# A change to a kernel

A Trainium2 kernel in raw Bass. Each change is traced through the code before it is run; then its result is given, and at the end why.

## The inputs

From the reference program:

~~~python
D_MODEL = 2048
BATCH = 1
SEQ = 256
DEPTH = 1
MIX_WIDTH = D_MODEL
DIFF_WIDTH = MIX_WIDTH // 2
MLA_WIDTH = MIX_WIDTH - DIFF_WIDTH
DH_DIFF = 64
DV_DIFF = 2 * DH_DIFF
H_DIFF = DIFF_WIDTH // DV_DIFF
QK_NOPE = 128
QK_ROPE = 64
QK_HEAD = QK_NOPE + QK_ROPE
V_MLA = 128
H_MLA = MLA_WIDTH // V_MLA
Q_LORA = 512
KV_LORA = 256
ROPE_THETA = 10000.0
D_FF = ((8 * D_MODEL + 3 * 256 - 1) // (3 * 256)) * 256
REL_BUCKETS = 32
REL_MAX_DIST = 128
Q_BLOCK = 128
EPS = 1e-6
Q_DIFF_COLS = H_DIFF * 2 * DH_DIFF
K_DIFF_COLS = H_DIFF * 2 * DH_DIFF
V_DIFF_COLS = H_DIFF * DV_DIFF
IN_COLS = Q_DIFF_COLS + K_DIFF_COLS + V_DIFF_COLS + Q_LORA + KV_LORA + QK_ROPE
N_MEM = 256
BRANCH_W = 1024
N_BRANCH = 3
CHUNK = 128
SG_GROUPS = 8
SG_GROUP_W = BRANCH_W // SG_GROUPS
SSM_GROUP_W = 16
SSM_GROUPS = BRANCH_W // SSM_GROUP_W
SSM_STATE = 64
XA_HEADS = 4
XA_HEAD_DIM = BRANCH_W // XA_HEADS
N_IN = 7 * BRANCH_W + N_BRANCH * D_MODEL
DT_MIN = 1e-3
DT_MAX = 1e-1
EIG_CLIP = 1e-4
def setup_inputs(seed=0):
    out = dict(first_inputs(seed))
    for name, value in second_inputs(seed + 1).items():
        if name != "x":
            out[name + "_2"] = value
    return out
def setup_inputs(seed=0):
    import zlib
    import numpy as np
    out = dict(_drawn_inputs(seed))
    spreads = {}
    factors = {'g_norm1': 8.0,
     'g_q_diff': 8.0,
     'g_k_diff': 8.0,
     'lambda_vecs': 8.0,
     'g_subln': 23.774,
     'g_q_a': 8.0,
     'g_kv_a': 8.0,
     'g_q_mla': 8.0,
     'g_k_mla': 8.0,
     'g_norm2': 7.068,
     'mem_norm_g_2': 41.711,
     'sg_ln_g_2': 42.456,
     'sg_ln_b_2': 64.0,
     'ssm_a_re_2': 64.0,
     'ssm_a_im_2': 26.352,
     'ssm_log_dt_2': 27.616,
     'ssm_b_re_2': 35.032,
     'ssm_b_im_2': 37.008,
     'ssm_c_re_2': 36.416,
     'ssm_c_im_2': 37.72,
     'glu_w_2': 27.0,
     'glu_b_2': 64.0,
     'pre_norm_g_2': 4.963,
     'post_norm_g_2': 8.0,
     'sg_w_2': 2.723,
     'sg_b_2': 8.0,
     'ssm_d_2': 8.0}
    for name, (base, spread) in spreads.items():
        noise = np.random.default_rng([zlib.crc32(name.encode()), seed]).standard_normal(out[name].shape)
        drawn = base * np.exp(spread * noise) if base else spread * noise
        out[name] = __import__('jax').numpy.asarray(drawn.astype(out[name].dtype))
    for name, factor in factors.items():
        out[name] = (out[name] * factor).astype(out[name].dtype)
    return out
~~~

## The kernel

This version passes the check below. Parts that the changes do not touch are left out, as marked.

~~~python
from contextlib import ExitStack, contextmanager
import numpy as np
import concourse.bass as bass
from concourse import mybir
F32 = mybir.dt.float32
F32R = mybir.dt.float32r
ALU = mybir.AluOpType
ACT = mybir.ActivationFunctionType
AXX = mybir.AxisListType.X
P = 128
SEQ = 256
TT = SEQ // P
D = 2048
KD = D // P
W = 512
# ... lines 16 to 19 left out
BW = 1024
IN2 = 7 * BW + 3 * D
SLOTS = 4
RING = 4
AW = 2 * W
LAMBDA_INIT = 0.2
# ... lines 26 to 40 left out
SMALL_DMAS = 8
S0 = "gggg"
# ... lines 43 to 46 left out
IN_ORDER = (6, 7, 0, 1, 2, 3, 4, 5)
G8 = "gggggggg"
B2 = "bbg" * 8
B7 = "gbgbgbgbgbgbgbg"
N0 = "gbgbgbgbgbgbgg"
D_EVEN = "gbgbgbgbgbgbgbgb"
D_FIRST = "ggggggggbbbbbbbb"
D_LATE = "ggggbbgbbgbbgbbg"
RING_AGAIN = (8, 9)
BY_RING = 7
QUARTERS = 4
TAU = 64
# ... lines 59 to 65 stand in the diff
          "a0", "a1", "a2", "a3", "read2", "x0", "x1", "x2", "x3", "read3", "y00", "y01", "y10", "y11", "b0", "b1", "b2", "b3",
          "m0", "m1", "m2", "m3", "m4", "m5", "m6", "m7"])
TILE = {name: k for k, name in enumerate(TILES)}
# ... lines 69 to 71 left out
class Place:
    SERIES = ("raw", "ring", "fold", "unit", "block", "chunk", "ada", "head", "norm", "tanh", "high", "link")
    def __init__(self, engine, name, link):
        self.engine, self.name, self.sem = engine, name, link
        self.n = dict.fromkeys(self.SERIES, 0)
        self.i, self.per = None, {}
    def at(self, series, ahead=0):
        v = self.n[series] + ahead
        return v if self.i is None or not self.per.get(series) else self.i * self.per[series] + v
    def step(self, series, k=1):
        self.n[series] += k
    def slot(self, series, slots):
        assert self.i is None or self.per.get(series, 0) % slots == 0
        return self.n[series] % slots
    def behind(self, start, u):
        return start + u - self.n["unit"]
    def landed(self):
        v = 16 * (self.n["raw"] // SLOTS + 1)
        return v if self.i is None else self.i * (16 * self.per["raw"] // SLOTS) + v
    def link(self, ins):
        ins.then_inc(self.sem, 1)
        self.step("link")
        self.engine.wait_ge(self.sem, self.at("link"))
    @contextmanager
    def loop(self, key, count, **per):
        if self.sem is not None:
            per["link"] = LINKS.get((self.name, key), 0)
        before = dict(self.n)
# ... lines 100 to 108 left out
def build(nc, t, out):
    ctx = ExitStack()
    with ctx:
        def sb(name, shape, dt=F32, stack=ctx):
            return stack.enter_context(nc.sbuf_tensor(name, shape, dt))
        def sem(name):
            return ctx.enter_context(nc.semaphore(name))
        sb("front", [P, 96])
        raw = sb("raw", [P, SLOTS, 2, W])
        w_hi = sb("w_hi", [P, SLOTS, 2, W], F32R)
        w_lo = sb("w_lo", [P, SLOTS, 2, W], F32R)
        x_hi = sb("x_hi", [P, KD, SEQ], F32R)
        x_lo = sb("x_lo", [P, KD, SEQ], F32R)
        kv_mem = sb("kv_mem", [P, 4096])
        mem_kT = kv_mem[:, 0:2048].rearrange("p (k t) -> p k t", t=SEQ)
        mem_v = kv_mem[:, 2048:4096].rearrange("p (a n) -> p a n", a=TT)
# ... lines 125 to 127 left out
        ident = sb("ident", [P, P])
# ... lines 129 to 133 left out
        mod_cols = sb("mod_cols", [P, 4, KD])
        comb = sb("comb", [P, 3, KD])
# ... lines 136 to 138 left out
        stats = sb("stats", [P, 12, TT])
        head_stats = sb("head_stats", [P, 64])
        lam = sb("lam", [P, 8])
# ... lines 142 to 152 left out
        def col(name, k=0, n=1):
            at = ROWS[name][0] + k
            return cols[:, at:at + n]
        with ExitStack() as ph:
# ... lines 157 to 164 stand in the diff
            lv_rows = sb("lv_rows", [P, 4, 64], stack=ph)
            rb_rows = sb("rb_rows", [32, HD], stack=ph)
            rb_wide = sb("rb_wide", [32, P], stack=ph)
            onehot = sb("onehot", [32, W], stack=ph)
            rb_line = sb("rb_line", [P, W], stack=ph)
# ... lines 170 to 234 left out
        wide_c = [prep[:, (4 + k) * BW:(5 + k) * BW] for k in range(2)]
        sgw = prep[:, BW:2 * BW].rearrange("p (g n) -> p g n", n=P)
# ... lines 237 to 239 left out
        psum = ctx.enter_context(nc.psum_tensor("psum", [P, 8, W], F32))
        line_dram = nc.dram_tensor("rel_line", (HD, P, W), F32, kind="Internal").ap()
        x1_dram = nc.dram_tensor("x1_kept", (P, TT * D), F32, kind="Internal").ap()
# ... lines 243 to 248 stand in the diff
        tile_free = [sem("tile0_free"), sem("tile1_free")]
        chunks_turned, chunks_high, chunks_taken = sem("chunks_turned"), sem("chunks_high"), sem("chunks_taken")
        ada_summed, ada_taken = sem("ada_summed"), sem("ada_taken")
        norm_asked, norm_given = sem("norm_asked"), sem("norm_given")
# ... lines 253 to 255 left out
        rows_in, mem_in, x_in, small_in, gate_b_in = (sem(n) for n in ("rows_in", "mem_in", "x_in", "small_in", "gate_b_in"))
        consts_set, c_tanh = sem("consts_set"), sem("c_tanh")
        mem_scaled, x_scaled, comb_set = sem("mem_scaled"), sem("x_scaled"), sem("comb_set")
        line_summed, line_set, line_out, bias_in = (sem(n) for n in ("line_summed", "line_set", "line_out", "bias_in"))
        heads_spread = sem("heads_spread")
        lam_dots, lam_exp = sem("lam_dots"), sem("lam_exp")
# ... lines 262 to 276 left out
        y_summed, y_squared, y_poly, y_tanh, y_set = (sem("y_" + n) for n in ("summed", "squared", "poly", "tanh", "set"))
# ... lines 278 to 282 left out
        def tok_view(x):
            return x.rearrange("(a p) n -> p a n", p=P)
        def pair(p):
            return psum[:, 2 * p:2 * p + 2, :]
        block = ctx.enter_context(nc.Block())
        @block.sync
        def _(sp):
            pl = Place(sp, "sp", None)
            views = {n: rows_view(t[n]) for n in (
                "w_ada", "w_in", "w_q_b", "w_kv_b", "w_out", "w_gate", "w_up", "w_down", "xa_wk", "xa_wv",
                "w_in_2", "glu_w", "w_branch", "w_out_2")}
            def walk(name, k, c, width=W):
# ... lines 295 to 300 stand in the diff
                    if kind == "b":
                        s = pl.slot("ring", RING)
                        sp.wait_ge(ring_used, pl.at("ring", 1))
                        sp.dma_start(ring[:, s, :], views["w_ada"][:, k, c:c + AW]).then_inc(ring_landed[s], 16)
                        pl.step("ring")
# ... lines 306 to 312 stand in the diff
                        pl.step("fold")
                    else:
                        name, k, c, width = next(src)
                        sp.dma_start(raw[:, s, :, 0:width], views[name][:, k:k + 2, bass.ds(c, width)]).then_inc(landed[s], 16)
                    pl.step("raw")
            def first_weights():
                for name, c in (("xa_wk", 0), ("xa_wv", 0), ("xa_wk", W), ("xa_wv", W)):
                    for k in range(0, KD, 2):
                        yield name, k, c, W
                for b in IN_ORDER:
# ... lines 323 to 333 stand in the diff
            load(A4)
            for b in range(3):
                load(C_Q[b], walk("w_q_b", 0, b * W, W))
            for b in range(4):
                load("g", walk("w_kv_b", 0, b * W, W))
            load(A8)
            for b in range(4):
                if b == 0:
                    load(D_FIRST[:8], walk("w_out", 0, 0, W))
                    sp.wait_ge(head_done, 2 + 16)
# ... lines 344 to 375 left out
            with pl.loop("w_out_2", 2, raw=16) as i:
                load(S0 + S0, walk("w_out_2", 0, i * 2 * W, W))
                load(S0 + S0, walk("w_out_2", 0, i * 2 * W + W, W))
            for a in range(TT):
                for h in range(2):
                    sp.wait_ge(out_set, 2 * a + h + 1)
                    sp.dma_start(tok_view(out)[:, a, h * BW:(h + 1) * BW], out_t[:, a, h * BW:(h + 1) * BW]).then_inc(stored, 16)
            sp.wait_ge(stored, 16 * 2 * TT)
        @block.tensor
# ... lines 385 to 391 stand in the diff
            pe.sem_inc(chunks_taken, 2)
            pe.sem_inc(ada_taken, 1)
            pe.sem_inc(head_done, 2)
            pe.sem_inc(tanh_used, 1)
            def turn(srcs, rows=P):
                bank = 4 + pl.slot("chunk", 2)
                pe.wait_ge(chunks_taken, pl.at("chunk", 1))
                for j, src in enumerate(srcs):
                    r = src.shape[0]
                    last = pe.transpose(psum[0:src.shape[1], bank, j * P:j * P + r], src, ident[0:r, 0:r])
                last.then_inc(chunks_turned, 1)
                pl.step("chunk")
            def turn_all(x, tiles):
                for k in range(0, tiles, 2):
                    turn([x[:, a, (k + j) * P:(k + j + 1) * P] for j in range(2) for a in range(TT)])
            def operand_ready():
                pe.wait_ge(chunks_taken, pl.at("chunk", 2))
            def banks_free():
                operand_ready()
                pe.wait_ge(pair_taken[0], (pl.n["block"] + 1) // 2 + 1)
                pe.wait_ge(pair_taken[1], pl.n["block"] // 2 + 1)
            state = {}
            def begin(hi, lo, tile, units, width=W):
                state.update(hi=hi, lo=lo, tile=tile, u=0, units=units, width=width)
            def multiply(seg):
                for kind in seg:
                    if kind != "g":
                        pl.step("fold")
                        pl.step("ring" if kind == "b" else "raw")
                        continue
                    pl.step("raw")
                    b, u, units, width = pl.slot("block", 2), state["u"], state["units"], state["width"]
                    if u == 0:
                        pe.wait_ge(pair_taken[b], pl.at("block", 0) // 2 + 1 if pl.i is None else taken_value(b))
                    pe.wait_ge(raw_used, pl.at("raw", SLOTS))
                    s = pl.slot("unit", SLOTS)
                    for a in range(TT):
                        for kk in range(2):
                            k = state["tile"] + 2 * u + kk
                            cut = slice(a * P, (a + 1) * P)
                            for n, (x, w) in enumerate(((state["hi"], w_hi), (state["lo"], w_hi), (state["hi"], w_lo))):
                                last = pe.matmul(pair(b)[:, a, 0:width], x[:, k, cut], w[:, s, kk, 0:width],
                                                 start=(u == 0 and kk == 0 and n == 0),
                                                 stop=(u == units - 1 and kk == 1 and n == 2))
                    last.then_inc(units_multiplied, 1)
                    pl.step("unit")
                    state["u"] += 1
                    if state["u"] == units:
                        pl.step("block")
            def taken_value(b):
                return pl.i * (pl.per["block"] // 2) + (pl.n["block"] // 2 + 1)
            def sum_ada():
                g = pl.n["ada"]
                if g < BY_RING:
                    pe.wait_ge(ring_used, RING + KD * (g + 1))
                elif g in RING_AGAIN:
                    pe.wait_ge(ring_used, RING + KD * (g + 1 - RING_AGAIN[0] + BY_RING))
                else:
                    pe.wait_ge(raw_used, pl.at("raw", SLOTS))
                pe.wait_ge(ada_taken, pl.at("ada", 1))
                at = sums_of(g)
                if g // 2 in (2, 5):
                    for j in range(2):
                        last = pe.matmul(psum[:, 6 + j, :], ones[:, :], at[:, j * W:(j + 1) * W], start=True, stop=True)
                else:
                    for j in range(8):
# ... lines 458 to 480 stand in the diff
                for u in range(8):
# ... lines 482 to 510 stand in the diff
                pe.wait_ge(chunks_taken, pl.at("chunk", 1))
                for j, k in enumerate((18, 8, 13, 20, 21)):
                    last = pe.transpose(psum[:, bank, j * 32:(j + 1) * 32], sm[:, k, :], ident[0:32, 0:32])
                last.then_inc(chunks_turned, 1)
                pl.step("chunk")
# ... lines 516 to 519 left out
            for n in range(1, 8):
                begin(x_hi, x_lo, 0, 8, in_width(IN_ORDER[n]))
                seg = B7 if n < 7 else G8
# ... lines 523 to 538 left out
            def turn_first():
                pe.wait_ge(ada_taken, pl.at("ada", 1))
                pe.wait_ge(chunks_taken, pl.at("chunk", 2))
# ... lines 542 to 546 left out
            def score_first():
                for s, bank in enumerate((0, 5)):
                    pe.wait_ge(head_taken, s + 1)
                    if s == 0:
                        pe.wait_ge(pair_taken[0], (pl.n["block"] + 1) // 2 + 1)
# ... lines 552 to 611 left out
            pe.wait_ge(pair_taken[0], (pl.n["block"] + 1) // 2 + 1)
            pe.wait_ge(chunks_taken, pl.at("chunk", 2))
            pe.wait_ge(head_max, 2)
            turn_diff(2)
            pe.wait_ge(pair_taken[1], pl.n["block"] // 2 + 1)
# ... lines 617 to 829 left out
            pe.wait_ge(chunks_taken, pl.at("chunk", 1))
# ... lines 831 to 847 left out
            pe.wait_ge(tile_free[0], TILE["B2"] // 2 + 1)
# ... lines 849 to 961 left out
        def _(act):
            pl = Place(act, "act", act_link)
            act.dma_start(ident[:, :], t["ident"]).then_inc(c_in, 16)
            for name, source in WIDE_ROWS.items():
# ... lines 966 to 973 stand in the diff
                        s, r = pl.slot("unit", SLOTS), pl.slot("raw", SLOTS)
                        act.wait_ge(landed[r], pl.landed())
                        act.wait_ge(units_multiplied, pl.at("unit", 1))
                        act.activation(w_hi[:, s, :, 0:width], raw[:, r, :, 0:width], ACT.Copy).then_inc(hi_ready, 1)
                        pl.step("unit")
                    pl.step("raw")
            def high(hi, scales=None, shifts=None, bank=None):
                c = pl.slot("chunk", 2)
                act.wait_ge(chunks_turned, pl.at("chunk", 1))
                if bank is None:
                    bank = 4 + c
                else:
                    act.wait_ge(chunks_taken, pl.at("chunk", 1))
                if scales is None:
                    src = psum[:, bank, :]
                else:
# ... lines 990 to 993 left out
                    src = turned[:, c, :]
                act.activation(hi, src.rearrange("p (k t) -> p k t", t=SEQ), ACT.Copy).then_inc(chunks_high, 1)
                pl.step("chunk")
            def high_all(hi, tiles, scale=None, shift=None):
                for k in range(0, tiles, 2):
                    high(hi[:, k:k + 2, :], scale and [scale(k), scale(k + 1)], shift and [shift(k), shift(k + 1)])
            def high_and_split(hi, kinds, scale=None, shift=None):
                for k in range(0, KD, 2):
                    high(hi[:, k:k + 2, :], scale and [scale(k), scale(k + 1)], shift and [shift(k), shift(k + 1)], 4 + k // 2 % 4)
                    split(kinds)
            def skip_chunks(n):
                pl.step("chunk", n)
            def all_multiplied():
                act.wait_ge(units_multiplied, pl.at("unit", SLOTS))
            def copy_out(dst, beyond, width=W):
                p = pl.slot("block", 2)
# ... lines 1010 to 1015 stand in the diff
            def tanh_out(dst, beyond):
                p = pl.slot("block", 2)
                act.wait_ge(units_multiplied, pl.at("unit", SLOTS - beyond))
                act.wait_ge(tanh_used, pl.at("tanh", 1))
                act.activation(dst, pair(p), ACT.Tanh, scale=0.5).then_inc(tanh_ready, 1)
                pl.step("tanh")
            def mean_square(x, junk, slot):
                for a in range(TT):
                    last = act.activation(junk[a], x[:, a, :], ACT.Square, accum_out=stats[:, slot, a:a + 1])
                    if a == 0:
                        pl.link(last)
                last.then_inc(norm_asked, 1)
# ... lines 1028 to 1077 stand in the diff
                return proj[:, :, b * W:b * W + in_width(b)]
            def evicted():
                act.wait_ge(pair_taken[0], taken_count(0))
                act.wait_ge(pair_taken[1], taken_count(1))
            def square_latent():
                for slot, lo, hi in ((3, 3072, 3584), (4, 3584, 3840)):
                    for a in range(TT):
                        last = act.activation(squares[:, a, 0:hi - lo], proj[:, a, lo:hi], ACT.Square, accum_out=stats[:, slot, a:a + 1])
# ... lines 1086 to 1088 left out
            def square_heads(a):
                act.activation(squares[:, a, :], proj[:, a, 0:D], ACT.Square).then_inc(qk_squared, 1)
            def high_latent(k):
                high(c_hi[:, k:k + 2, :], [col("g_q_a", k + j) if k < 4 else col("g_kv_a", k - 4 + j) for j in range(2)])
            def take_weights(s, dst, h):
                act.wait_ge(head_wT, h)
                act.activation(dst, psum[:, 4 * s, :], ACT.Copy).then_inc(head_wT_taken, 1)
            def begin_diff(ahead):
                for s in range(2):
# ... lines 1098 to 1100 left out
                    act.activation(stT[:, s, 0, SEQ:2 * SEQ], psum[:, bank, SEQ:2 * SEQ], ACT.Identity,
                                   scale=col("g_k_diff")).then_inc(head_taken, 1)
# ... lines 1103 to 1112 left out
            for n in range(1, 8):
                width = in_width(IN_ORDER[n])
# ... lines 1115 to 1142 left out
            def square_out():
                for s in range(2):
                    take_weights(s, stT[:, s, 1, :], pl.at("head", s + 1))
                for s in range(2):
                    act.wait_ge(head_out, pl.at("head", s + 1))
                    for a in range(TT):
                        last = act.activation(staged[:, s, 4 + a, :], psum[:, 4 * s + 3, a * P:(a + 1) * P], ACT.Square,
                                              scale=P ** -0.5, accum_out=stats[:, 5 + s, a:a + 1])
                    last.then_inc(norm_asked, 1)
            def high_diff(i):
                for s in range(2):
                    act.wait_ge(head_oT, pl.at("head", s + 1))
                    pl.link(act.activation(turned[:, s, 0:SEQ], psum[:, 4 * s + 3, 256:512], ACT.Identity, scale=comb[:, 2, 0:1]))
                    act.activation(x_hi[:, i * 2 + s:i * 2 + s + 1, :], turned[:, s, 0:SEQ].unsqueeze(1), ACT.Copy).then_inc(head_high, 1)
# ... lines 1157 to 1216 left out
            def high_mla(i):
                for s in range(2):
                    act.wait_ge(head_oT, pl.at("head", s + 1))
                    act.activation(x_hi[:, i * 2 + 8 + s:i * 2 + 9 + s, :], psum[:, 4 * s + 1, 256:512].unsqueeze(1),
                                   ACT.Copy).then_inc(head_high, 1)
# ... lines 1222 to 1242 left out
            for b in range(4):
                seg = D_FIRST if b == 0 else D_LATE if b == 2 else D_EVEN
# ... lines 1245 to 1256 left out
            def ffn_body(seg, at=None):
                split(seg + seg + S0)
                if at is not None:
                    high_hidden(at)
                    act.wait_ge(chunks_turned, pl.at("chunk", 0))
# ... lines 1262 to 1452 left out
            act.wait_ge(units_multiplied, first + BR0_END + SLOTS)
# ... lines 1454 to 1465 left out
            for k in range(4):
                act.activation(yb_hi[:, 2 * k:2 * k + 2, :], uT[:, 2 * k:2 * k + 2, :], ACT.Copy, scale=0.5).then_inc(yb_high, 1)
            up_to(204)
            branch_gate()
            for b in range(2):
                up_to(212 + 4 * b)
                act.wait_ge(glu_summed, b + 1)
                act.activation(th, th, ACT.Tanh, scale=0.5).then_inc(tanh_ready, 1)
# ... lines 1474 to 1476 left out
            act.wait_ge(units_multiplied, first + BR2_END + SLOTS)
# ... lines 1478 to 1480 left out
            act.wait_ge(units_multiplied, first + GLU_END + SLOTS)
# ... lines 1482 to 1491 left out
            for b in range(4):
                split("g" * max(0, first + min(F_END + 8 * b + 8 + LEAD, OUT_END) - pl.n["unit"]))
                p = pl.slot("block", 2)
                act.wait_ge(units_multiplied, first + F_END + 8 * b + 8 + SLOTS)
# ... lines 1496 to 1502 left out
        def _(dve):
            pl = Place(dve, "dve", dve_link)
            link = pl.link
            def work(seg, width=W):
                for kind in seg:
                    r = pl.slot("raw", SLOTS)
                    if kind == "g":
                        s = pl.slot("unit", SLOTS)
                        dve.wait_ge(hi_ready, pl.at("unit", 1))
                        dve.tensor_tensor(w_lo[:, s, :, 0:width], raw[:, r, :, 0:width], w_hi[:, s, :, 0:width].bitcast(F32),
                                          ALU.subtract).then_inc(raw_used, 1)
                        pl.step("unit")
                    else:
                        g, k = pl.n["fold"] // KD, pl.n["fold"] % KD
                        to, c = sums_of(g), c_act[:, 2, k:k + 1]
                        if kind == "b":
                            s = pl.slot("ring", RING)
                            src = ring[:, s, :]
                            dve.wait_ge(ring_landed[s], 16 * (pl.n["ring"] // RING + 1))
                            dve.wait_ge(ring_used, pl.at("ring", RING))
                            before = g - 1 if g < BY_RING else g
                        else:
                            src = raw[:, r, :, :].rearrange("p a n -> p (a n)")
                            dve.wait_ge(landed[r], pl.landed())
                            dve.wait_ge(raw_used, pl.at("raw", SLOTS))
                            before = g
                        if k:
                            last = dve.scalar_tensor_tensor(to, src, c, to, ALU.mult, ALU.add)
                        else:
                            if before > 0:
                                dve.wait_ge(ada_summed, before)
                            last = dve.tensor_scalar(to, src, c, None, ALU.mult)
                        pl.step("fold")
                        if kind == "b":
                            last.then_inc(ring_used, 1)
                            pl.step("ring")
                            continue
                        last.then_inc(raw_used, 1)
                    pl.step("raw")
            def take_ada(g):
                dve.wait_ge(ada_summed, g + 1)
                if g // 2 in (2, 5):
                    c = g % 2 * AW
                    row = gate_row[:, c:c + AW].rearrange("p (a n) -> p a n", a=2)
                    dve.tensor_tensor(row, psum[:, 6:8, :], row, ALU.add).then_inc(ada_taken, 1)
                else:
                    m, c = {0: 0, 1: 1, 3: 2, 4: 3}[g // 2], g % 2 * 8
                    dve.tensor_tensor(mod_cols[:, m, c:c + 8], psum[:, 6, 0:8], b_cols[:, 8 * g:8 * g + 8], ALU.add).then_inc(ada_taken, 1)
            def low(hi, lo, from_turned=False, bank=None):
                c = pl.slot("chunk", 2)
                src = turned[:, c, :] if from_turned else psum[:, 4 + c, :]
                dve.wait_ge(chunks_high, pl.at("high", 1))
                dve.tensor_tensor(lo, src.rearrange("p (k t) -> p k t", t=SEQ), hi.bitcast(F32), ALU.subtract).then_inc(chunks_taken, 1)
                pl.step("chunk")
                pl.step("high")
# ... lines 1558 to 1564 left out
            def plain(copies):
                c = pl.slot("chunk", 2)
                dve.wait_ge(chunks_turned, pl.at("chunk", 1))
                for dst, lo, n in copies:
                    last = dve.tensor_copy(dst, psum[:, 4 + c, lo:lo + n])
                last.then_inc(chunks_taken, 1)
                pl.step("chunk")
            plain([(col("c", 0, KD), 0, KD)])
            dve.wait_ge(c_tanh, 1)
# ... lines 1574 to 1612 stand in the diff
                cut = slice(64 * g, 64 * g + 64)
                dve.tensor_scalar(sm[:, 3, cut], sm[:, 2, cut], ldt[:, g:g + 1], None, ALU.mult)
                last = dve.tensor_scalar(sm[:, 4, cut], sm[:, 1, cut], ldt[:, g:g + 1], None, ALU.mult)
            link(last)
            link(dve.tensor_scalar(row(5), row(4), 1.0 / (2 * np.pi), ROUND, ALU.mult, ALU.add))
            link(dve.tensor_scalar(row(5), row(5), ROUND, None, ALU.subtract))
            link(dve.scalar_tensor_tensor(row(6), row(5), -TWO_PI[0], row(4), ALU.mult, ALU.add))
# ... lines 1620 to 1626 stand in the diff
            dve.scalar_tensor_tensor(row(12), row(7), 2.0, row(11), ALU.mult, ALU.mult)
            dve.scalar_tensor_tensor(row(13), row(7), 1.0, row(11), ALU.add, ALU.mult)
            link(dve.tensor_tensor(row(14), row(9), row(9), ALU.mult))
            link(dve.scalar_tensor_tensor(row(15), row(14), 2.0, row(13), ALU.mult, ALU.mult))
            dve.tensor_tensor(row(16), row(12), row(15), ALU.subtract)
# ... lines 1632 to 1639 left out
            link(dve.tensor_tensor(row(20), row(20), row(21), ALU.add))
            link(dve.tensor_tensor(row(20), row(20), row(22), ALU.mult))
            dve.tensor_tensor(row(21), row(17), row(2), ALU.mult)
# ... lines 1643 to 1652 stand in the diff
                for slot, lo, hi in ((3, 3072, 3584), (4, 3584, 3840)):
                    for a in range(TT):
                        last = dve.tensor_scalar(proj[:, a, lo:hi], proj[:, a, lo:hi], stats[:, slot, a:a + 1], None, ALU.mult)
# ... lines 1656 to 1664 left out
            def stage_diff(i, s, ahead=0):
                dve.wait_ge(norm_given, heads_given + i + ahead + 1)
                if i + ahead:
                    dve.wait_ge(head_turned, 2 * (i + ahead - 1) + s + 1)
                for n in range(2):
                    h = 2 * (i + ahead) + s
                    src = proj[:, :, 1024 * n + P * h:1024 * n + P * (h + 1)].rearrange("p a (c d) -> p a c d", c=2)
# ... lines 1672 to 1685 left out
            for n in range(1, 8):
                seg, width = B7 if n < 7 else G8, in_width(IN_ORDER[n])
                if n == 1:
                    work(seg[:4])
                    c = pl.slot("chunk", 2)
                    dve.wait_ge(chunks_turned, pl.at("chunk", 1))
                    dve.tensor_copy(ssm_cols[:, :, :].rearrange("p k j -> p (k j)"), psum[:, 4 + c, 0:160]).then_inc(chunks_taken, 1)
# ... lines 1693 to 1732 left out
            def take_out(s, h, from_turned, dst, src):
                dve.wait_ge(head_high, h)
                dve.tensor_tensor(dst, src.unsqueeze(1), from_turned, ALU.subtract).then_inc(head_done, 1)
# ... lines 1736 to 1749 left out
            def scale_diff():
                for s in range(2):
                    dve.wait_ge(norm_given, pl.at("norm", s + 1))
# ... lines 1753 to 1832 left out
            dve.wait_ge(norm_given, pl.at("norm", 2))
# ... lines 1834 to 1908 left out
            for b in range(4):
                seg = D_FIRST if b == 0 else D_LATE if b == 2 else D_EVEN
# ... lines 1911 to 2411 left out
        def _(pool):
# ... lines 2413 to 2417 left out
            for name, (at, n) in ROWS.items():
                if name in WIDE_ROWS:
                    continue
                src = t[lines.get(name, name)]
# ... lines 2422 to 2599 left out
~~~

## The check

Each version is built for the chip and then run in the instruction-level simulator with its race detector on. The run must end, and the outputs must be finite and agree with the reference within bounds. A version can fail by a data race, a semaphore race, a deadlock, NaN or inf, wrong values, a read of memory that it has not written, or a refusal by the build. The simulator fills memory that was never written with NaN and refuses most reads of bytes that still belong to an earlier tile. The race detector takes semaphore waits and drains, with what follows from them, as order. Queue order serves between TensorE's matmuls and transposes, except in the row-tile case below; on another engine it does not order a compute instruction's write after an earlier compute instruction's read, whatever the distance. It also counts as data races, when nothing orders them, two engines on one PSUM bank and 32-partition quadrant, reads included; two matmuls from different row tiles of one tiling mode into one bank and quadrant; and two Pool instructions in which different Q7 cores both read or both write the same 16 partitions, the cores being counted from each operand's start partition. A wait on an engine's compute instruction covers its earlier compute instructions. Most reads of SBUF or PSUM bytes last written under another tensor's name are refused, padding included.

## Change 1, to the kernel above

~~~diff
--- before.py
+++ after.py
@@ -59,7 +59,10 @@
 PHASE_BLOCKS = SEQ // TAU
 LEAD = 4
 DOWN2 = 40
-DOWN1_END = 32 + 64 + 10 + 32 + 6 * 16 + 4 * 12
+MEM_UNITS = 4 * (D // 2 // P)
+MEM_ORDER = "bbbbbbbb" + "gggg" + "bbbbbbbb" + "bbg" * 24 + "gggg" + "bbbb"
+MEM_SUMS = {8: 0, 16: 1, 22: 2, 28: 3}
+DOWN1_END = 64 + 10 + 32 + 6 * 16 + 4 * 12
 XG_END, BR0_END, BR2_END, GLU_END, F_END, OUT_END = 112, 160, 208, 216, 264, 296
 TILES = (["bx0", "bx1", "bx2", "bx3", "B0", "B1", "B2", "B3", "C0", "C1", "C2", "C3", "G0", "G1", "z0", "z1", "z2", "z3",
           "read0", "q0", "q1", "s0", "w0", "s1", "q2", "o0", "w1", "s2", "q3", "o1", "w2", "s3", "o2", "w3", "o3", "read1",
@@ -157,8 +160,8 @@
             x_tok = sb("x_tok", [P, TT, D], stack=ph)
             m_tok = sb("m_tok", [P, TT, D], stack=ph)
             ring = sb("ring", [P, RING, AW], stack=ph)
-            k_tok = sb("k_tok", [P, TT, BW], stack=ph)
-            junk0 = sb("junk0", [P, D], stack=ph)
+            mem_T = sb("mem_T", [P, KD, SEQ], stack=ph)
+            k_tok = m_tok[:, 0, :].rearrange("p (a n) -> p a n", a=TT)
             acc_b = sb("acc_b", [P, AW], stack=ph)
             b_rows = sb("b_rows", [96, P], stack=ph)
             v_rows = sb("v_rows", [NROWS, P], stack=ph)
@@ -243,6 +246,7 @@
         landed = [sem(f"landed{i}") for i in range(SLOTS)]
         ring_landed = [sem(f"ring_landed{i}") for i in range(RING)]
         ring_used = sem("ring_used")
+        mem_used = sem("mem_used")
         raw_used, hi_ready, units_multiplied = sem("raw_used"), sem("hi_ready"), sem("units_multiplied")
         pair_taken = [sem("pair0_taken"), sem("pair1_taken")]
         tile_full, tile_high = sem("tile_full"), sem("tile_high")
@@ -295,6 +299,16 @@
                 while True:
                     yield name, k, c, width
                     k += 2
+            def load_mem(seg, src):
+                for kind in seg:
+                    if kind == "b":
+                        load("b")
+                        continue
+                    s = pl.slot("raw", SLOTS)
+                    sp.wait_ge(mem_used, pl.at("raw", 1))
+                    name, k, c, width = next(src)
+                    sp.dma_start(raw[:, s, :, :], views[name][:, k:k + 2, c:c + width]).then_inc(landed[s], 16)
+                    pl.step("raw")
             def load(seg, src=None):
                 for kind in seg:
                     k, c = pl.n["fold"] % KD, pl.n["fold"] // KD * AW
@@ -306,7 +320,10 @@
                         pl.step("fold")
                         continue
                     s = pl.slot("raw", SLOTS)
-                    sp.wait_ge(raw_used, pl.at("raw", 1))
+                    if pl.i is None and pl.n["raw"] < MEM_UNITS + SLOTS:
+                        sp.wait_ge(mem_used, pl.at("raw", 1))
+                    else:
+                        sp.wait_ge(raw_used, pl.at("raw", 1))
                     if kind == "a":
                         sp.dma_start(raw[:, s, :, :].rearrange("p a n -> p (a n)"),
                                      views["w_ada"][:, k, c:c + AW]).then_inc(landed[s], 16)
@@ -323,11 +340,8 @@
                     for k in range(0, KD, 2):
                         yield "w_in", k, b * W, in_width(b)
             ahead = first_weights()
-            load("bbbbgggg", ahead)
-            load("b" * KD)
-            for m in range(3):
-                load(B2, ahead)
-            load(G8 + N0, ahead)
+            load_mem(MEM_ORDER, ahead)
+            load(N0, ahead)
             for b in range(1, 6):
                 load(B7, ahead)
             load("gbgbgb" + "g" * 9, ahead)
@@ -385,7 +399,8 @@
         def _(pe):
             pl = Place(pe, "pe", None)
             pe.sem_inc(units_multiplied, SLOTS)
-            pe.sem_inc(raw_used, SLOTS)
+            pe.sem_inc(raw_used, SLOTS + MEM_UNITS)
+            pe.sem_inc(mem_used, SLOTS)
             pe.sem_inc(ring_used, RING)
             pe.sem_inc(pair_taken[0], 1)
             pe.sem_inc(pair_taken[1], 1)
@@ -458,23 +473,40 @@
                         last = pe.matmul(psum[:, 6, j:j + 1], at[:, j * P:(j + 1) * P], ones[:, 0:1], start=True, stop=True)
                 last.then_inc(ada_summed, 1)
                 pl.step("ada")
+            def turn_chunk(x, before, u, ready=None):
+                if u >= 4:
+                    pe.wait_ge(chunks_taken, 2 + before + u - 3)
+                if ready:
+                    ready(u)
+                for j in range(2):
+                    for a in range(TT):
+                        last = pe.transpose(psum[:, 4 + u % 4, (2 * j + a) * P:(2 * j + a + 1) * P],
+                                            x[:, a, (2 * u + j) * P:(2 * u + j + 1) * P], ident[:, :])
+                last.then_inc(chunks_turned, 1)
+                pl.step("chunk")
+            def multiply_mem(units):
+                for _ in range(units):
+                    n = pl.n["raw"]
+                    u, b, r = n % 8, pl.slot("block", 2), pl.slot("raw", SLOTS)
+                    if u == 0:
+                        pe.wait_ge(pair_taken[b], pl.n["block"] // 2 + 1)
+                    pe.wait_ge(landed[r], pl.landed())
+                    for a in range(TT):
+                        for kk in range(2):
+                            last = pe.matmul(pair(b)[:, a, :], mem_T[:, 2 * u + kk, a * P:(a + 1) * P], raw[:, r, kk, :],
+                                             start=(u == 0 and kk == 0), stop=(u == 7 and kk == 1))
+                    last.then_inc(mem_used, 1)
+                    pl.step("raw")
+                    if u == 7:
+                        pl.step("block")
+                    if n + 1 in MEM_SUMS and MEM_SUMS[n + 1] < 3:
+                        sum_ada()
             def turn_and_multiply(x, kinds, ready=None, between=None):
                 before = pl.n["chunk"]
                 operand_ready()
                 pe.wait_ge(ada_taken, pl.at("ada", 1))
-                def turn_chunk(u):
-                    if u >= 4:
-                        pe.wait_ge(chunks_taken, 2 + before + u - 3)
-                    if ready:
-                        ready(u)
-                    for j in range(2):
-                        for a in range(TT):
-                            last = pe.transpose(psum[:, 4 + u % 4, (2 * j + a) * P:(2 * j + a + 1) * P],
-                                                x[:, a, (2 * u + j) * P:(2 * u + j + 1) * P], ident[:, :])
-                    last.then_inc(chunks_turned, 1)
-                    pl.step("chunk")
                 for u in range(4):
-                    turn_chunk(u)
+                    turn_chunk(x, before, u, ready)
                 if between:
                     between()
                 begin(x_hi, x_lo, 0, 8)
@@ -482,29 +514,32 @@
                     pe.wait_ge(chunks_taken, 2 + before + u + 1)
                     multiply(kinds[u] if isinstance(kinds, list) else kinds)
                     if u + 4 < 8:
-                        turn_chunk(u + 4)
+                        turn_chunk(x, before, u + 4, ready)
             pe.wait_ge(c_in, 16 * 2)
             turn([v_rows[0:KD, :]])
             pe.wait_ge(consts_set, 3)
             pe.wait_ge(rows_in, 16 * ROW_DMAS)
             pe.wait_ge(wide_rows_in, 16 * len(WIDE_ROWS))
             turn([b_rows[:, :], v_rows[:, :]])
+            pe.wait_ge(mem_in, 16)
+            operand_ready()
+            before_mem = pl.n["chunk"]
+            for u in range(4):
+                turn_chunk(m_tok, before_mem, u)
+            for u in range(8):
+                pe.wait_ge(chunks_taken, 2 + before_mem + u + 1)
+                multiply_mem(1)
+                if u + 4 < 8:
+                    turn_chunk(m_tok, before_mem, u + 4)
             pe.wait_ge(small_in, 16 * SMALL_DMAS)
             pe.wait_ge(heads_spread, 1)
             pe.matmul(psum[:, 7, :], rb_wide[:, :], onehot[:, :], start=True, stop=True).then_inc(line_summed, 1)
-            multiply("b" * KD)
-            pe.wait_ge(mem_scaled, 2)
-            turn_all(m_tok, KD)
+            multiply_mem(20)
+            multiply(MEM_ORDER.replace("g", ""))
             sum_ada()
-            operand_ready()
-            for m in range(3):
-                begin(x_hi, x_lo, 0, 8)
-                multiply(B2)
-                sum_ada()
-            begin(x_hi, x_lo, 0, 8)
-            multiply(G8[:4])
+            pe.wait_ge(line_set, 1)
             pe.wait_ge(x_scaled, 2)
-            turn_and_multiply(x_tok, ["gb"] * 6 + ["g"] * 2, between=lambda: multiply(G8[4:]))
+            turn_and_multiply(x_tok, ["gb"] * 6 + ["g"] * 2, between=lambda: multiply_mem(4))
             def turn_steps():
                 pe.wait_ge(steps_set, 1)
                 bank = 4 + pl.slot("chunk", 2)
@@ -966,8 +1001,9 @@
                 at, n = ROWS[name]
                 act.dma_start(v_rows[at:at + n, :], t[source].rearrange("(k n) -> k n", n=P)).then_inc(
                     c_in if name == "c" else wide_rows_in, 16)
+                if name == "c":
+                    act.dma_start(m_tok[:, :, :], tok_view(t["mem_2"])).then_inc(mem_in, 16)
             act.dma_start(b_rows[:, :], t["b_ada"].rearrange("(k n) -> k n", n=P)).then_inc(wide_rows_in, 16)
-            act.dma_start(m_tok[:, :, :], tok_view(t["mem_2"])).then_inc(mem_in, 16)
             def split(seg, width=W):
                 for kind in seg:
                     if kind == "g":
@@ -1010,6 +1046,13 @@
                 act.wait_ge(units_multiplied, pl.at("unit", SLOTS - beyond))
                 act.activation(dst, pair(p)[:, :, 0:width], ACT.Copy).then_inc(pair_taken[p], 1)
                 pl.step("block")
+            def copy_mem(dst, block):
+                p = pl.slot("block", 2)
+                act.wait_ge(mem_used, SLOTS + 8 * (block + 1))
+                for a in range(TT):
+                    last = act.activation(dst[:, a, :], pair(p)[:, a, :], ACT.Copy, scale=stats[:, 0, a:a + 1])
+                last.then_inc(pair_taken[p], 1)
+                pl.step("block")
             def taken_count(p):
                 n = pl.n["block"]
                 return (n + 1 - p) // 2 + 1
@@ -1028,50 +1071,46 @@
                 pl.step("norm")
             act.wait_ge(chunks_taken, 2 + 1)
             act.activation(c_act[:, 0, :], col("c", 0, KD), ACT.Tanh, scale=0.5).then_inc(c_tanh, 1)
+            skip_chunks(2)
+            act.wait_ge(chunks_taken, 2 + 2)
+            for u in range(8):
+                act.wait_ge(chunks_turned, pl.at("chunk", 1))
+                for j in range(2):
+                    last = act.activation(mem_T[:, 2 * u + j, :], psum[:, 4 + u % 4, j * SEQ:(j + 1) * SEQ], ACT.Identity,
+                                          scale=col("mem_g", 2 * u + j))
+                last.then_inc(chunks_taken, 1)
+                pl.step("chunk")
+                if u == 0:
+                    act.dma_start(x_tok[:, :, :], tok_view(t["x"])).then_inc(x_in, 16)
             act.wait_ge(mem_in, 16)
-            mean_square(m_tok, [junk0[:, :], junk0[:, :]], 0)
-            act.dma_start(x_tok[:, :, :], tok_view(t["x"])).then_inc(x_in, 16)
-            act.wait_ge(norm_given, 1)
-            for a in range(TT):
-                act.activation(m_tok[:, a, :], m_tok[:, a, :], ACT.Copy, scale=stats[:, 0, a:a + 1]).then_inc(mem_scaled, 1)
+            spread = x_hi[:, :, :].rearrange("p (a k) t -> p a (k t)", a=TT)
+            squared = [spread[:, a, :] for a in range(TT)]
+            mean_square(m_tok, squared, 0)
             act.wait_ge(small_in, 16 * SMALL_DMAS)
             act.activation(ldt[:, :], ldt[:, :], ACT.Exp).then_inc(dt_ready, 1)
-            skip_chunks(2)
-            act.wait_ge(chunks_taken, 2 + 2)
-            high_all(x_hi, KD, lambda k: col("mem_g", k))
             act.wait_ge(x_in, 16)
             act.wait_ge(norm_asked, 1)
-            mean_square(x_tok, [junk0[:, :], junk0[:, :]], 1)
-            split(S0)
+            mean_square(x_tok, squared, 1)
             act.wait_ge(lam_dots, 1)
             act.activation(lam[:, 2:4], lam[:, 0:2], ACT.Exp).then_inc(lam_exp, 1)
             act.wait_ge(norm_given, 2)
             for a in range(TT):
                 act.activation(x_tok[:, a, :], x_tok[:, a, :], ACT.Copy, scale=stats[:, 1, a:a + 1]).then_inc(x_scaled, 1)
-            split(S0 + S0)
-            copy_out(k_tok[:, :, 0:W], 4)
-            split(S0 + S0)
-            copy_out(mem_v[:, :, 0:W], 4)
-            split(S0 + S0)
-            copy_out(k_tok[:, :, W:2 * W], 4)
-            split(S0)
+            copy_mem(k_tok[:, :, 0:W], 0)
             act.wait_ge(angles_set, 1)
             act.activation(sm[:, 7, :], sm[:, 3, :], ACT.Tanh, scale=0.5)
             act.activation(sm[:, 8, :], sm[:, 6, :], ACT.Sin)
             act.activation(sm[:, 9, :], sm[:, 6, :], ACT.Sin, scale=0.5).then_inc(sines_set, 1)
+            copy_mem(mem_v[:, :, 0:W], 1)
+            copy_mem(k_tok[:, :, W:2 * W], 2)
+            pl.step("raw", MEM_UNITS)
             act.wait_ge(comb_set, 1)
-            xa_end = pl.n["unit"] + SLOTS
-            split("ggg")
-            act.wait_ge(units_multiplied, xa_end)
             for k in range(0, KD, 2):
                 high(x_hi[:, k:k + 2, :], [comb[:, 0, k + j:k + j + 1] for j in range(2)], [mod_cols[:, 0, k + j:k + j + 1] for j in range(2)],
                      4 + k // 2 % 4)
-                if k == 0:
-                    split("g")
-                elif k == 4:
-                    copy_out(mem_v[:, :, W:2 * W], 4)
-                elif k > 4:
-                    split("g" if k < 14 else "")
+                split("g" if k < 12 else "gg" if k == 12 else "")
+                if k == 6:
+                    copy_mem(mem_v[:, :, W:2 * W], 3)
             skip_chunks(1 + 4)
             act.wait_ge(chunks_taken, pl.at("chunk", -3))
             def cols_of(b):
@@ -1574,39 +1613,21 @@
             dve.wait_ge(chunks_taken, pl.at("chunk", 2))
             link(dve.scalar_tensor_tensor(c_act[:, 1, :], c_act[:, 0, :], 1.0, col("c", 0, KD), ALU.add, ALU.mult))
             link(dve.tensor_scalar(c_act[:, 2, :], c_act[:, 1, :], 0.5, None, ALU.mult))
-            work("bbbb")
+            work("b" * 6)
             plain([(b_cols[:, :], 0, 96), (cols[:, KD:], P + KD, NROWS - KD)])
             dve.wait_ge(chunks_taken, pl.at("chunk", 2))
             link(dve.tensor_scalar(comb[:, 2, 0:1], col("g_subln"), 1.0 - LAMBDA_INIT, None, ALU.mult))
-            work("bbbb")
-            dve.wait_ge(line_summed, 1)
-            dve.tensor_copy(rb_line[:, :], psum[:, 7, :]).then_inc(line_set, 1)
+            pl.step("chunk", 8)
+            work("b" * 4)
+            dve.wait_ge(small_in, 16 * SMALL_DMAS)
             lv = lv_rows[:, :, :].rearrange("p (a b) n -> p a b n", b=2)
             link(dve.tensor_tensor(lv[:, :, 0, :], lv[:, :, 0, :], lv[:, :, 1, :], ALU.mult))
             dve.tensor_reduce(lam[:, 0:2], lv[:, :, 0, :], AXX, ALU.add).then_inc(lam_dots, 1)
             def row(k):
                 return sm[:, k, :]
-            for k in range(0, KD, 2):
-                work("b")
-                low(x_hi[:, k:k + 2, :], x_lo[:, k:k + 2, :], True)
-            work("bbg" * 2)
-            take_ada(0)
+            work("b" * 6)
             pl.step("norm", 2)
-            work("bbg" * 6)
-            work("bbg" * 2)
-            take_ada(1)
-            pl.step("block", 4)
-            dve.wait_ge(lam_exp, 1)
-            link(dve.tensor_tensor(lam[:, 4:5], lam[:, 2:3], lam[:, 3:4], ALU.subtract))
-            link(dve.tensor_scalar(lam[:, 5:6], lam[:, 4:5], LAMBDA_INIT, -1.0, ALU.add, ALU.mult))
-            work("bbg" * 6)
-            work("bbg" * 2)
-            take_ada(2)
-            work("bbg" * 6)
-            work(S0)
-            take_ada(3)
-            dve.wait_ge(ada_taken, 1 + 4)
-            dve.scalar_tensor_tensor(comb[:, 0, :], mod_cols[:, 1, :], 1.0, col("g_norm1", 0, KD), ALU.add, ALU.mult).then_inc(comb_set, 1)
+            work("b" * 4)
             dve.wait_ge(dt_ready, 1)
             link(dve.tensor_scalar(row(2), row(0), -1e-4, None, ALU.min))
             for g in range(2):
@@ -1620,7 +1641,16 @@
             link(dve.scalar_tensor_tensor(row(6), row(5), -TWO_PI[1], row(6), ALU.mult, ALU.add))
             link(dve.scalar_tensor_tensor(row(6), row(5), -TWO_PI[2], row(6), ALU.mult, ALU.add))
             dve.tensor_scalar(row(6), row(6), 3.1415925, -3.1415925, ALU.min, ALU.max).then_inc(angles_set, 1)
-            work(S0)
+            work("b" * 4)
+            take_ada(0)
+            dve.wait_ge(line_summed, 1)
+            dve.tensor_copy(rb_line[:, :], psum[:, 7, :]).then_inc(line_set, 1)
+            work("b" * 4)
+            dve.wait_ge(lam_exp, 1)
+            link(dve.tensor_tensor(lam[:, 4:5], lam[:, 2:3], lam[:, 3:4], ALU.subtract))
+            link(dve.tensor_scalar(lam[:, 5:6], lam[:, 4:5], LAMBDA_INIT, -1.0, ALU.add, ALU.mult))
+            work("b" * 8)
+            take_ada(1)
             dve.wait_ge(sines_set, 1)
             link(dve.tensor_scalar(row(10), row(7), -1.0, 1.0, ALU.mult, ALU.add))
             link(dve.reciprocal(row(11), row(10)))
@@ -1643,10 +1673,18 @@
             link(dve.tensor_tensor(row(23), row(16), row(1), ALU.mult))
             link(dve.tensor_tensor(row(21), row(21), row(23), ALU.subtract))
             dve.tensor_tensor(row(21), row(21), row(22), ALU.mult).then_inc(steps_set, 1)
-            work("ggg")
+            work("b" * 16)
+            take_ada(2)
+            work("b" * 12)
+            pl.step("block", 4)
+            pl.step("raw", MEM_UNITS)
+            work("bb")
+            take_ada(3)
+            dve.wait_ge(ada_taken, 1 + 4)
+            dve.scalar_tensor_tensor(comb[:, 0, :], mod_cols[:, 1, :], 1.0, col("g_norm1", 0, KD), ALU.add, ALU.mult).then_inc(comb_set, 1)
             for k in range(0, KD, 2):
                 low(x_hi[:, k:k + 2, :], x_lo[:, k:k + 2, :], True)
-                work({2: "b", 4: "b", 12: "g", 14: ""}.get(k, "gb"))
+                work({0: "bg", 2: "bg", 10: "gb", 12: "gg", 14: "b"}.get(k, "gb"))
             dve.wait_ge(gate_b_in, 16)
             def scale_latent():
                 dve.wait_ge(norm_given, pl.at("norm", 2))
~~~

### Trace

1. Hunks in the diff's order.
- Constants: `MEM_UNITS` = 4·8 = 32, `MEM_ORDER`, `MEM_SUMS`; `DOWN1_END` drops by 32.
- SBUF: `mem_T` added, `junk0` and the `k_tok` tensor removed, `k_tok` becomes a view of `m_tok[:, 0, :]`.
- Semaphore `mem_used` added.
- SP: `load_mem` added; `load` waits on `mem_used` below raw index 36; the load sequence is replaced.
- PE: initial `raw_used` is 36 and `mem_used` 4; `turn_chunk` is hoisted, `multiply_mem` added, start sequence redone on banks 0 to 7.
- ACT: the `m_tok` DMA moves forward, `copy_mem` is added, `mem_T` is produced, squares go to `x_hi`, splits are redone.
- DVE: `work` calls and `take_ada` are redistributed, `rb_line` is copied later, raw steps 32.

2. Space. `mem_T` takes 16·256·4 = 16384 bytes per partition. `k_tok` (2·1024·4 = 8192) and `junk0` (2048·4 = 8192) give back 16384. Growth is zero.

3. Does `k_tok` overwrite live `m_tok`? Readers are the PE transposes and ACT's `mean_square(m_tok, ...)`. `copy_mem(…, 0)` waits `mem_used >= 4 + 8`, and the last transpose (u=7) is issued after unit 3, ahead of unit 7's increment. ACT's own reads are covered by `act.wait_ge(norm_asked, 1)`. Closed for the printed readers; later consumers of `k_tok` are left out.

4. Squares in `x_hi`: the view is [P, 2, 2048]. The second `mean_square` follows the `norm_asked` wait, and the first `high` follows `norm_given >= 2`. The accumulator goes to `stats`, as before. Ordered.

5. Is the fp32 matmul legal and right? `mem_T` and `raw` are both F32, and the output `pair(b)[:, a, :]` is 512 fp32, one bank. The Trainium skill's PSUM page limits one matmul output to one bank, which holds. The row scale `stats[:, 0, a:a + 1]` is applied at eviction on token partitions, so it commutes with the product. Values stand.

6. Banks 4 to 7. Before chunk u=4, PE waits `chunks_taken >= 2 + 2 + 4 - 3 = 5`, which ACT's first take provides; before unit 7 it waits 12, so bank 7 is free for the `line_summed` matmul. DVE reads bank 7 and increments `line_set`, and PE waits `line_set` before the x chunks. `sum_ada` for g = 0 to 3 uses bank 6. ACT starts incrementing `chunks_taken` only after seeing 4, so DVE's waits for 3 and 4 have a single source. No conflict here.

7. Raw slots. SP unit n waits `mem_used >= n+1`: n=4 needs 5, which is unit 0 multiplied. n=32 to 35 wait 33 to 36, units 28 to 31. n=36 waits `raw_used >= 37`, the first DVE use above the initial 36. PE after its raw step to 33 waits 37. These agree.

8. Early progress: can the reordered start hang?
- `take_ada(0)` comes after 6+4+6+4+4 = 24 folds. It needs PE unit 7, which SP issues after 16+8 = 24 ring loads; ring load index 23 waits `ring_used >= 24`, 20 folds. Met.
- `take_ada(1)` comes at 36 folds. Unit 15 lies behind 16+24 = 40 ring loads, needing 36 folds. Met exactly.
- `take_ada(2)` comes at 52. Unit 21 lies behind 52 ring loads, needing 48. Met.
- Block 2 needs `pair_taken[0] >= 2` from `copy_mem(…, 0)`, after `norm_given >= 2`; none of ACT's printed prerequisites needs block 2.
- `take_ada(3)` comes at 66; PE needs `ring_used >= 4+64`, and fold 64 waits only `ada_summed >= 3`. Met.

The start goes through.

9. Does the number of ring pieces loaded by SP equal the number folded by DVE? SP before: 4 + 16 + 3·16 = 68, plus 6 in `N0`. SP after: `MEM_ORDER` has 8+8+48+4 = 68, plus 6 in `N0`. Then five `B7` give 35 and `"gbgbgb"` gives 3. Total 112 = 7·16, which is `BY_RING` groups, both before and after.

10. DVE before: 4+4+8 = 16; `bbg` 24 times gives 48, so 64. The tail has `gb` at k = 0, 6, 8, 10 and `b` at k = 2, 4, so 6, giving 70. Six `B7` in the n loop would make 42, total 112, matching SP.

11. DVE after: 6, 10, 16, 20, 24, 28, 36, 52, 64, 66. The tail `{0: "bg", 2: "bg", 10: "gb", 12: "gg", 14: "b"}` with default `gb` has one `b` at k = 0, 2, 4, 6, 8, 10 and 14, which is 7, giving 73. The n loop is not in the diff, so DVE now asks for 115 pieces where SP loads 112. Part of the loop body is left out, but the balance needs only that it is unchanged: the demand rose by 3 and the supply did not.

12. Are the `g` units balanced? Old SP: 4 + 24 + 8 + 8 = 44, then 40, then 12, which is 96, or 12 blocks of 8. New SP: `MEM_ORDER` holds 4+24+4 = 32, `N0` 8, then 40, then `"gbgbgb" + "g" * 9` 12, which is 92. PE still multiplies 32 + 64 = 96. The old order was four units ahead through `G8`, and the tail line was not lengthened. So SP goes on to `load(A4)` with four `w_in` units unloaded; the content of `A4` is left out.

13. Which mismatch is met first? After n=0 DVE has folded 73, after n=5 it has 73+35 = 108. In n=6, pieces 108 to 111 are folded, and the next `b` has index 112. It waits `ring_landed[0] >= 16 * (112 // 4 + 1)` = 464, while 28 loads of slot 0 give 448. At that point DVE has used raw units up to about 84 (32 + 8 + 40 + 5 in n=6).

14. Can SP ever issue the 113th ring load? The next ring pieces belong to groups 8 and 9 (`RING_AGAIN`), behind group 7 through raw. SP's raw index 92 waits `raw_used >= 93`, the use of unit 88, which DVE makes only after the stuck fold. SP stops there, PE stops on `raw_used` for unit 85, ACT runs out of w slots on `units_multiplied`. Nothing breaks the cycle, and the misaligned raw data of step 12 is not reached.

15. PE's `multiply(MEM_ORDER.replace("g", ""))` steps its ring and fold counters by 68 where 64 was the old figure; its printed waits use neither counter. Harmless there.

16. Weighing. Steps 2 to 8 leave no earlier fault in the printed code. The ring imbalance of three pieces is certain on every schedule and is met in block n=6; the missing four weight units would stop or spoil the kernel just afterwards. The forecast is a hang, with DVE waiting for a ring piece that SP cannot load.

Verdict before the run: it deadlocks (chance of passing: 4 in 100).

### Result

The version deadlocked.

~~~text
DeadlockException: Deadlock detected!
simulate(): machine quiescent with 40 timeline(s) still parked — deadlock:
  core 0 I-11978: parked on SemWait { wait: SyncWait { sync_type: semaphore, id: 101, ant_name: Some("landed1"), wait_mode: sem_ge_imm, wait_value: Some(368), wait_reg: None }, receive_overhead_ns: 4 }
  core 0 I-15102: parked on SemWait { wait: SyncWait { sync_type: semaphore, id: 104, ant_name: Some("ring_landed0"), wait_mode: sem_ge_imm, wait_value: Some(464), wait_reg: None }, receive_overhead_ns: 11 }
  core 0 I-18097: parked on SemWait { wait: SyncWait { sync_type: semaphore, id: 124, ant_name: Some("norm_asked"), wait_mode: sem_ge_imm, wait_value: Some(5), wait_reg: None }, receive_overhead_ns: 8 }
  core 0 I-3192: parked on SemWait { wait: SyncWait { sync_type: semaphore, id: 110, ant_name: Some("raw_used"), wait_mode: sem_ge_imm, wait_value: Some(90), wait_reg: None }, receive_overhead_ns: 29 }
~~~

## Trying a fix

Steps 11 to 14: `ring_landed0` at 464 is DVE's fold 112, after raw use 84. SP's `raw_used` 90 belongs to raw load 89, which needs use 85. `landed1` 368 is that load, likely awaited by ACT. Step 12's four missing `g` loads and step 15's count need mending too.

~~~diff
--- before.py
+++ after.py
@@ -342,5 +342,5 @@
             ahead = first_weights()
             load_mem(MEM_ORDER, ahead)
-            load(N0, ahead)
+            load(S0 + N0, ahead)
             for b in range(1, 6):
                 load(B7, ahead)
@@ -536,5 +536,5 @@
             pe.matmul(psum[:, 7, :], rb_wide[:, :], onehot[:, :], start=True, stop=True).then_inc(line_summed, 1)
             multiply_mem(20)
-            multiply(MEM_ORDER.replace("g", ""))
+            multiply("b" * 4 * KD)
             sum_ada()
             pe.wait_ge(line_set, 1)
@@ -1685,5 +1685,5 @@
             for k in range(0, KD, 2):
                 low(x_hi[:, k:k + 2, :], x_lo[:, k:k + 2, :], True)
-                work({0: "bg", 2: "bg", 10: "gb", 12: "gg", 14: "b"}.get(k, "gb"))
+                work({0: "bg", 2: "bg", 8: "g", 10: "g", 12: "gg", 14: ""}.get(k, "gb"))
             dve.wait_ge(gate_b_in, 16)
             def scale_latent():
~~~

DVE reaches the n loop with 66 + 4 = 70 folds and 40 raw pieces; SP stands at 74 and 44 after `N0`, as in the passing kernel, and ends at 112 and 96. Raw loads 32 to 35 wait for memory units 28 to 31, which need no ring piece beyond index 67, so the new loads close no cycle. The remaining risk is a race or wrong value in later left-out code, above all around `k_tok` inside `m_tok`. Chance of passing: 80 in 100.

The patched version passed the check.

The run confirms that the counts now balance; the patched version was not run on a chip. It cures the fault and keeps the whole change. DVE folds three pieces fewer ahead of n=1; dropping `work("bb")` alone would have removed only two of them. "SP's `raw_used` 90" is unproven: PE waits for 90 too, for unit 85. Step 15's count was not shown to "need mending": no printed wait uses it. No hunk was tested alone.

## Why change 1 failed

The deciding rule is the code's own counting of waits: every ring piece that DVE folds must be one that SP loads. Before the change both sides came to 112, and SP's 96 raw loads matched PE's demand. A chip would be harmed too: the Trainium skill's "Debugging Trainium Hangs" lists unsatisfiable semaphore waits as a cause of hangs (not run).

The trace in hindsight. The verdict before the run was right. Step 11 decided it, with 73 pieces folded before n=1; step 13's wait value is the message's own.

Step 14 is false twice. "SP stops there", said of raw index 92: index 89 already waits `raw_used >= 90`, and the count is stuck at 89. "ACT runs out of w slots on `units_multiplied`": `split` waits `landed` first, and raw unit 89 never lands, which fits the printed `landed1` wait.

Step 11 rested on the partly left-out n loop, and step 12 on the unseen `A4`; the result confirms the ring count. The second fault, four missing `g` loads, was real by count and is gone in the patched version; its effect alone was not run.

To carry over. When a shared load schedule is re-cut across engines, total each kind of piece per engine over the whole phase, unchanged loops included, and compare the supply with each consumer's demand.
